# A change to a kernel

A Trainium2 kernel in raw Bass. Each change is traced through the code before it is run; then its result is given, and at the end why.

## The inputs

From the reference program:

~~~python
D_MODEL = 1024
BATCH = 1
SEQ = 512
DEPTH = 1
DEC_BATCH = 8
DEC_SEQ = 8
PAST_LEN = 4096
PAGE_SIZE = 128
H_M = 4
DH_M = D_MODEL // (2 * H_M)
W_M = H_M * DH_M
H_F = 8
DH_F = D_MODEL // (2 * H_F)
W_F = H_F * DH_F
D_MIX = W_M + W_F
N_IN = 4 * W_M + 2 * H_M + 3 * W_F + H_F
D_FF = -(-8 * D_MODEL // (3 * 256)) * 256
CHUNK = 128
Q_BLOCK = 128
FOX_F_BIAS = 4.0
EPS = 1e-6
kernel_name = 'hymba_mlstm_fox_decode_step'
_drawn_inputs = setup_inputs
def setup_inputs(seed: int = 0) -> dict:
    key = jax.random.key(seed)
    ks = jax.random.split(key, 24)
    n_pages = PAST_LEN // PAGE_SIZE
    n_pool = (DEC_BATCH * n_pages * 5) // 4
    nrm = lambda kk, shape, s=1.0: s * jax.random.normal(kk, shape, jnp.float32)
    return {
        'x_prompt': nrm(ks[0], (BATCH, SEQ, D_MODEL)),
        'x_sample': nrm(ks[1], (DEC_BATCH, DEC_SEQ, D_MODEL)),
        'cache_fox_k': nrm(ks[2], (DEPTH, n_pool, PAGE_SIZE, H_F, DH_F)),
        'cache_fox_v': nrm(ks[3], (DEPTH, n_pool, PAGE_SIZE, H_F, DH_F)),
        'cache_fox_logf': jax.nn.log_sigmoid(nrm(ks[4], (DEPTH, n_pool, PAGE_SIZE, H_F)) + FOX_F_BIAS),
        'page_table': jax.random.permutation(ks[5], n_pool)[: DEC_BATCH * n_pages].reshape(DEC_BATCH, n_pages).astype(jnp.int32),
        'state_mlstm_C': nrm(ks[6], (DEPTH, DEC_BATCH, H_M, DH_M, DH_M), 0.5),
        'state_mlstm_n': nrm(ks[7], (DEPTH, DEC_BATCH, H_M, DH_M), 0.5),
        'state_mlstm_m': nrm(ks[8], (DEPTH, DEC_BATCH, H_M)),
        'norm_mix_g': 1.0 + nrm(ks[9], (DEPTH, D_MODEL), 0.01),
        'w_in': nrm(ks[10], (DEPTH, D_MODEL, N_IN), D_MODEL ** -0.5),
        'b_m_igate': nrm(ks[11], (DEPTH, H_M), 0.1),
        'b_m_fgate': jnp.linspace(3.0, 6.0, H_M)[None, :] + nrm(ks[12], (DEPTH, H_M), 0.1),
        'b_f_fgate': FOX_F_BIAS + nrm(ks[13], (DEPTH, H_F), 0.1),
        'mlstm_head_g': 1.0 + nrm(ks[14], (DEPTH, W_M), 0.01),
        'w_out': nrm(ks[15], (DEPTH, D_MIX, D_MODEL), D_MIX ** -0.5),
        'norm_ffn_g': 1.0 + nrm(ks[16], (DEPTH, D_MODEL), 0.01),
        'w_gate': nrm(ks[17], (DEPTH, D_MODEL, D_FF), D_MODEL ** -0.5),
        'w_up': nrm(ks[18], (DEPTH, D_MODEL, D_FF), D_MODEL ** -0.5),
        'w_down': nrm(ks[19], (DEPTH, D_FF, D_MODEL), D_FF ** -0.5),
        'norm_final_g': 1.0 + nrm(ks[20], (D_MODEL,), 0.01),
    }
def setup_inputs(seed=0):
    import zlib
    import numpy as np
    out = dict(_drawn_inputs(seed))
    spreads = {}
    factors = {'cache_fox_logf': 3.644,
     'norm_mix_g': 2.931,
     'mlstm_head_g': 8.0,
     'norm_ffn_g': 8.0,
     'norm_final_g': 5.872}
    for name, (base, spread) in spreads.items():
        noise = np.random.default_rng([zlib.crc32(name.encode()), seed]).standard_normal(out[name].shape)
        drawn = base * np.exp(spread * noise) if base else spread * noise
        out[name] = jnp.asarray(drawn.astype(out[name].dtype))
    for name, factor in factors.items():
        out[name] = (out[name] * factor).astype(out[name].dtype)
    return out
~~~

## The kernel

This version passes the check below. Parts that the changes do not touch are left out, as marked.

~~~python
from contextlib import ExitStack
import numpy as np
import concourse.bass as bass
from concourse import mybir
F32 = mybir.dt.float32
F32R = mybir.dt.float32r
I32 = mybir.dt.int32
ALU = mybir.AluOpType
ACT = mybir.ActivationFunctionType
AX = mybir.AxisListType
P = 128
D = 1024
KT = D // P
SEQ, DB, DS = 512, 8, 8
NS = DB * DS
T = SEQ + NS
TH = T // 2
ST = SEQ // P
HM, DM = 4, 128
HF, DF = 8, 64
NJ = HF // 2
DFF = 2816
FT = DFF // P
PAGES, PAGE = 32, 128
PC = 4
NCH = PAGES // PC
CH = NCH + 1
PAST = PAGES * PAGE
EPS = 1e-6
NEG = -1e30
ROWS_F, ROWS_FF = 32, 64
GR = ROWS_FF + HF
QM, KM, VM, OM, QF, KF, VF = 0, 4, 8, 12, 16, 20, 24
NT_IN = 28
WT = KT * P
WSLOT = 2 * WT
ROUNDS = (12, 10)
U0_OUT = NT_IN
U0_FF = NT_IN + KT
H_AT, X_AT, W_AT = 0, 2 * KT * T, 3 * KT * T
PT_AT = W_AT + 6 * WT
ROWS_AT = PT_AT + NT_IN * T
ACT_AT = W_AT + 6 * WSLOT
STAGE_AT = ACT_AT + 2 * ROUNDS[0] * T
ARENA = STAGE_AT + 2 * T + 448
HALF, OTHER_HALF = range(0, PC // 2), range(PC // 2, PC)
OUT_EARLY = 7
# ... lines 48 to 80 left out
WIDE_COLS = 3 * P + NS + DB + DB * NS + 2 * P + NS
ROW_COLS = HM * P + HF * P + NS + 2 * T
def build(nc, A):
    ctx = ExitStack()
    with ctx:
        def sb(name, shape, dt=F32):
            return ctx.enter_context(nc.sbuf_tensor(name, shape, dt))
        def sem(name):
            return ctx.enter_context(nc.semaphore(name))
        PS = ctx.enter_context(nc.psum_tensor("PS", [P, 8, 512], F32))
# ... lines 91 to 93 left out
        epsc = sb("epsc", [P, 1])
# ... lines 95 to 102 left out
        ones = wide[:, o:o + P]; o += P
# ... lines 104 to 119 left out
        wg = sb("wg", [P, KT, GR])
# ... lines 121 to 145 left out
        def take(words):
            at[0] += words
            assert at[0] <= ARENA, at[0]
            return arena[:, at[0] - words:at[0]]
        def rounded(name, words):
            at[0] += words
            assert at[0] <= ARENA, at[0]
            return nc.alloc_sbuf_tensor_at(name, [P, words], F32R, offset=base + 4 * (at[0] - words))[:, :]
        at[0] = H_AT
        h_hi = rounded("h_hi", KT * T).rearrange("p (k t) -> p k t", k=KT)
        h_lo = rounded("h_lo", KT * T).rearrange("p (k t) -> p k t", k=KT)
# ... lines 157 to 159 left out
        xT = take(KT * T).rearrange("p (k t) -> p k t", k=KT)
        mixT = xT
        at[0] = W_AT
        w_raw_in = [take(WT) for _ in range(2)]
        w_hi_in = [rounded(f"w_hi_in{i}", WT) for i in range(2)]
        w_lo_in = [rounded(f"w_lo_in{i}", WT) for i in range(2)]
        assert at[0] == PT_AT
        PT = take(NT_IN * T).rearrange("p (n t) -> p n t", n=NT_IN)
# ... lines 168 to 174 left out
        sq = take(2 * T).rearrange("p (a t) -> p a t", a=2)
        rb = take(T)
# ... lines 177 to 215 left out
        bias = [take(PAST) for _ in range(2)]
        at[0] = W_AT
        w_raw = [take(WSLOT) for _ in range(2)]
        w_hi = [rounded(f"w_hi{i}", WSLOT) for i in range(2)]
        w_lo = [rounded(f"w_lo{i}", WSLOT) for i in range(2)]
        assert at[0] == ACT_AT
        act_hi = rounded("act_hi", ROUNDS[0] * T).rearrange("p (n t) -> p n t", n=ROUNDS[0])
        act_lo = rounded("act_lo", ROUNDS[0] * T).rearrange("p (n t) -> p n t", n=ROUNDS[0])
        stage = take(2 * T).rearrange("p (a t) -> p a t", a=2)
        bscr = nc.dram_tensor("bias_scratch", [DB, HF, PAST], F32, kind="Internal").ap()
        names = """const_in x_in x_again small_in state_in idx_in lg_in w_in0 w_in1
            k_in0 k_in1 k_in2 k_in3 k_first0 k_first1 k_first2 k_first3
            v_last0 v_last1 v_last2 v_last3 v_in0 v_in1 v_in2 v_in3 bias_in0 bias_in1 bias_out out_dma zeroed
            sq_ready sq_used root_done rinv_done h_ready
# ... lines 230 to 236 left out
            sum_read sum_ready pv_done o_ready ot_done ot_evac
            y_ready y_out passed""".split()
        S = {n: sem(n) for n in names}
        w_in = [S["w_in0"], S["w_in1"]]
        k_in = [S[f"k_in{i}"] for i in range(4)]
        v_in = [S[f"v_in{i}"] for i in range(4)]
        k_first = [S[f"k_first{i}"] for i in range(4)]
        v_last = [S[f"v_last{i}"] for i in range(4)]
        bias_in = [S["bias_in0"], S["bias_in1"]]
        def pair(b):
            return PS[:, b:b + 2, 0:TH]
        def halves(ap):
            return ap.rearrange("p (a t) -> p a t", a=2)
        def stepped(ap, offset, dims):
            return bass.AP(ap.tensor, ap.offset + offset, [ap.ap[0], *dims])
        def hold_here(eng):
            eng.sem_inc(S["passed"], 1)
        def pages(eng, ring, sems, cache, b, c, part=range(PC)):
            hold_here(eng)
            slot = c % 4
            for g in part:
                pg = eng.value_load(ptab[0:1, bass.ds(b * PAGES + c * PC + g, 1)], min_val=0,
                                    max_val=A["npool"] - 1)
                dst = ring[slot][:, g]
                if cache is A["K"]:
                    dst = dst.rearrange("p j k -> p (j k)")
                eng.dma_start(dst, cache[bass.ds(pg, 1), :, :].rearrange("a p n -> p (a n)"))\
                   .then_inc(sems[slot], 16)
        blk = ctx.enter_context(nc.Block())
        @blk.sync
        def _(sp):
            sp.dma_start(xT[:, :, :], A["x"]).then_inc(S["x_in"], 16)
            sp.dma_start(wide[:, :], A["wide"]).then_inc(S["const_in"], 16)
            sp.dma_start(rowc[:, :], A["rows"]).then_inc(S["const_in"], 16)
            sp.dma_start(gains[:, :], A["gains"]).then_inc(S["const_in"], 16)
            sp.dma_start(wg[:, :, :], A["wgate"]).then_inc(S["small_in"], 16)
            sp.dma_start(gbias[:, :], A["gbias"]).then_inc(S["small_in"], 16)
            sp.dma_start(ptab[:, :], A["ptab"]).then_inc(S["small_in"], 16)
            sp.dma_start(mst[:, :], A["m"]).then_inc(S["small_in"], 16)
            sp.dma_start(nst[:, :, :], A["n"]).then_inc(S["small_in"], 16)
            def stream(slots, src, n, words, u0):
                def load(i, s):
                    v = i * 2 + (u0 + s - 1)
                    if not (isinstance(i, int) and v < 1):
                        sp.wait_ge(S["wl_ready"], v)
                    a = src[i * 2 + s] if isinstance(i, int) else \
                        src[bass.ds(i * 2 + s, 1), :, :].rearrange("a p n -> p (a n)")
                    sp.dma_start(slots[s][:, 0:words], a).then_inc(w_in[s], 16)
                for s in range(2):
                    load(0, s)
                with sp.Fori(1, n // 2) as i:
                    for s in range(2):
                        load(i, s)
            stream(w_raw_in, A["win"], NT_IN, WT, 0)
            sp.wait_ge(S["unit_done"], NT_IN)
            sp.dma_start(ctm[:, :, :, :], A["C"]).then_inc(S["state_in"], 16)
            def load_keys(b, c):
                if c >= 4:
                    sp.wait_ge(S["sc_done"], b * CH + c - 3)
                elif not (isinstance(b, int) and b == 0):
                    sp.wait_ge(S["sc_done"], (b - 1) * CH + c + 5)
                pages(sp, kring, k_in, A["K"], b, c, HALF if isinstance(b, int) and b == 0 else range(PC))
            def load_bias(b, par, wait):
                if wait:
                    sp.wait_ge(S["sc_evac"], (b - 1) * CH)
                for h in range(HF):
                    src = bass.AP(bscr.tensor, b * (HF * PAST) + h * PAST, [[0, DS], [1, PAST]])
                    sp.dma_start(bias[par][h * DS:(h + 1) * DS, :], src).then_inc(bias_in[par], 16)
            sp.wait_ge(S["small_in"], 5 * 16)
            sp.wait_ge(S["bias_out"], 8 * 16)
# ... lines 307 to 315 left out
            def batch(b, next_par):
                for c in range(NCH):
                    load_keys(b, c)
                    if c == 3 and next_par is not None:
                        load_bias(b + 1, next_par, True)
# ... lines 321 to 326 left out
            for c in range(NCH):
                sp.wait_ge(S["pv_done"], (DB - 1) * CH + c - 3 if c >= 4 else (DB - 2) * CH + c + 5)
                pages(sp, vring, v_last, A["V"], DB - 1, c, OTHER_HALF)
            sp.wait_ge(S["pv_done"], DB * CH)
            stream(w_raw, A["wout"], KT, WT, U0_OUT)
            sp.wait_ge(S["mixed"], KT)
            sp.dma_start(xT[:, :, :], A["x"]).then_inc(S["x_again"], 16)
            u0 = U0_FF
            for r, n in enumerate(ROUNDS):
                stream(w_raw, A[f"wgu{r}"], n, 2 * WT, u0)
                stream(w_raw, A[f"wdown{r}"], KT, n * P, u0 + n)
                u0 += n + KT
            sp.wait_ge(S["y_ready"], KT)
            sp.dma_start(A["o_y"], y[:, :, :]).then_inc(S["y_out"], 16)
            sp.wait_ge(S["y_out"], 16)
        @blk.gpsimd
        def _(pool):
            nc.gpsimd.memset(epsc[:, :], EPS).then_inc(S["zeroed"], 1)
            nc.gpsimd.memset(ca[:, :], 0.0).then_inc(S["zeroed"], 1)
            nc.gpsimd.memset(qbd[:, :, :, :], 0.0).then_inc(S["zeroed"], 1)
            pool.dma_start(pidx[:, :], A["pidx"]).then_inc(S["idx_in"], 16)
            pool.wait_ge(S["idx_in"], 16)
            pool.wait_ge(S["nh_ready"], KT)
            for half in range(2):
                nc.gpsimd.indirect_dma_start(
                    lg[:, half, :, :].rearrange("p h k -> p (h k)"), None, A["logf"],
                    bass.IndirectOffsetOnAxis(ap=pidx[:, half:half + 1], axis=0)).then_inc(S["lg_in"], 16)
            def split_low(i, s, raw, hi, lo, words, u0):
                u = i * 2 + (u0 + s)
                pool.wait_ge(S["wh_ready"], u + 1)
                nc.gpsimd.tensor_tensor(lo[s][:, 0:words], raw[s][:, 0:words], hi[s][:, 0:words].bitcast(F32),
                                        ALU.subtract).then_inc(S["wl_ready"], 1)
            def split_lows(n, raw, hi, lo, words, u0):
                with pool.Fori(0, n // 2) as i:
                    for s in range(2):
                        split_low(i, s, raw, hi, lo, words, u0)
            split_lows(NT_IN, w_raw_in, w_hi_in, w_lo_in, WT, 0)
            pool.wait_ge(S["page_done"], 1)
            for b in range(DB):
                pool.dma_start(bscr[b].rearrange("h (g k) -> g h k", g=PAGES),
# ... lines 367 to 369 left out
            pool.dma_start(A["o_m"], mout[:, :]).then_inc(S["out_dma"], 16)
            pool.wait_ge(S["tile_evac"], NT_IN)
            pool.dma_start(A["o_kf"], PT[:, KF:KF + NJ, :]).then_inc(S["out_dma"], 16)
            pool.dma_start(A["o_vf"], PT[:, VF:VF + NJ, :]).then_inc(S["out_dma"], 16)
# ... lines 374 to 379 left out
            def queries(b, par):
                if not (isinstance(b, int) and b < 2):
                    pool.wait_ge(S["sc_done"], (b - 1) * CH)
                for p2 in range(2):
                    rows = slice(p2 * DF, p2 * DF + DF)
                    dst = stepped(qbd[rows, par, :, :], p2 * DS, [[NS + 2 * DS, NJ], [1, DS]])
                    nc.gpsimd.tensor_copy(dst, qf_new[rows, :, bass.ds(b * DS, DS)]).then_inc(S["q_ready"], 1)
# ... lines 387 to 396 left out
            def batch(b, par):
                for c in range(NCH):
                    if c >= 4:
                        pool.wait_ge(S["pv_done"], b * CH + c - 3)
                    elif not (isinstance(b, int) and b == 0):
                        pool.wait_ge(S["pv_done"], (b - 1) * CH + c + 5)
                    pages(pool, vring, v_in, A["V"], b, c, HALF if isinstance(b, int) and b == DB - 1 else range(PC))
                    if c == 2 and par is not None:
                        queries(b + 2, par)
# ... lines 406 to 419 left out
        def _(act):
            a = nc.scalar
            def root(n):
                act.wait_ge(S["sq_used"], KT * (n + 1))
                a.activation(halves(rb[:, :]), pair(0), ACT.Sqrt, bias=epsc[:, 0:1], scale=1.0 / D)\
                    .then_inc(S["root_done"], 1)
            act.wait_ge(S["zeroed"], 2)
            root(0)
            def split_high(u, s, raw, hi, words, first=False):
                act.wait_ge(w_in[s], (u - s) * 8 + 16)
                if not first:
                    act.wait_ge(S["unit_done"], u - 1)
                    act.wait_ge(S["wl_ready"], u - 1)
                a.copy(hi[s][:, 0:words], raw[s][:, 0:words]).then_inc(S["wh_ready"], 1)
            def normalised(n):
                for kt in range(KT):
                    act.wait_ge(S["nh_ready"], n * KT + kt + 1)
                    a.copy(h_hi[:, kt, :], sq[:, kt % 2, :]).then_inc(S["nhi_ready"], 1)
            split_high(0, 0, w_raw_in, w_hi_in, WT, True)
            split_high(1, 1, w_raw_in, w_hi_in, WT, True)
# ... lines 440 to 444 left out
            def projected(i, ahead):
                for t in range(4):
                    u = i * 4 + t
                    if t < ahead:
                        split_high(u + 2, t % 2, w_raw_in, w_hi_in, WT)
                    act.wait_ge(S["unit_done"], u + 1)
                    dst = PT[:, bass.ds(u, 1), :].rearrange("p a (g t) -> p (a g) t", g=2)
                    a.copy(dst, pair(2 * t)).then_inc(S["tile_evac"], 1)
# ... lines 453 to 455 left out
            act.wait_ge(S["tile_evac"], NT_IN)
# ... lines 457 to 501 left out
            def fox_biases(h):
                act.wait_ge(S["fb_done"], h + 1)
                if h:
                    act.wait_ge(S["f_max"], ST * h)
                a.copy(ncb, PS[:, 0, :]).then_inc(S["fb_evac"], 1)
# ... lines 507 to 574 left out
            def split_highs(n, words, u0):
                with act.Fori(0, n // 2) as i:
                    for s in range(2):
                        split_high(i * 2 + (u0 + s), s, w_raw, w_hi, words)
# ... lines 579 to 585 left out
                def hidden(i, ahead, u0=u0, f0=f0):
                    for t in range(2):
                        m = i * 2 + t
                        if ahead:
                            split_high(m + (u0 + 2), t, w_raw, w_hi, 2 * WT)
                        act.wait_ge(S["gate_done"], m + (f0 + 1))
                        if not (f0 == 0 and isinstance(i, int) and i == 0):
                            act.wait_ge(S["act_done"], m + (f0 - 1))
                        a.activation(halves(stage[:, t, :]), pair(4 * t), ACT.Silu).then_inc(S["silu_done"], 1)
                        act.wait_ge(S["act_ready"], m + (f0 + 1))
                        a.copy(act_hi[:, bass.ds(m, 1), :].rearrange("p a t -> p (a t)"), stage[:, t, :])\
                            .then_inc(S["act_hi_done"], 1)
# ... lines 598 to 608 left out
        @blk.vector
        def _(dve):
            v = nc.vector
            def norm(n, highs):
                for kt in range(KT):
                    u = n * KT + kt
                    if u >= 2:
                        dve.wait_ge(S["sq_used"], u - 1)
                    v.tensor_tensor(sq[:, kt % 2, :], xT[:, kt, :], xT[:, kt, :], ALU.mult)\
                        .then_inc(S["sq_ready"], 1)
                dve.wait_ge(S["root_done"], n + 1)
                v.reciprocal(rb, rb).then_inc(S["rinv_done"], 1)
                dve.wait_ge(S["rinv_done"], n + 1)
                def scaled(kt, out, done):
                    v.scalar_tensor_tensor(out=out, in0=xT[:, kt, :],
                                           scalar=gains[:, n * KT + kt:n * KT + kt + 1],
                                           in1=rb, op0=ALU.mult, op1=ALU.mult).then_inc(S[done], 1)
                def low_half(kt):
                    dve.wait_ge(S["nhi_ready"], highs + kt + 1)
                    v.tensor_tensor(h_lo[:, kt, :], sq[:, kt % 2, :], h_hi[:, kt, :].bitcast(F32), ALU.subtract)\
                        .then_inc(S["h_ready"], 1)
                if n == 2:
                    for kt in range(KT):
                        scaled(kt, y[:, kt, :], "y_ready")
                    return
                for kt in range(KT):
                    if kt >= 2:
                        low_half(kt - 2)
                        dve.wait_ge(S["h_ready"], n * KT + kt - 1)
                        if n == 0:
                            dve.wait_ge(S["wg_used"], kt - 1)
                    scaled(kt, sq[:, kt % 2, :], "nh_ready")
                low_half(KT - 2)
                low_half(KT - 1)
            dve.wait_ge(S["x_in"], 16)
            dve.wait_ge(S["const_in"], 3 * 16)
            norm(0, 0)
            st = [0]
            def step(ins):
                st[0] += 1
                ins.then_inc(S["gate_step"], 1)
                dve.wait_ge(S["gate_step"], st[0])
            dve.wait_ge(S["small_in"], 5 * 16)
            dve.wait_ge(S["wg_used"], KT)
            v.tensor_scalar(halves(gx), PS[0:GR, 6:8, 0:TH], gbias[:, 0:1], None, ALU.add)\
                .then_inc(S["gate_evac"], 1)
# ... lines 655 to 705 left out
            dve.wait_ge(S["tile_evac"], NT_IN)
# ... lines 707 to 720 left out
            R = ROWS_F + HM
# ... lines 722 to 735 left out
            def mstep(ins):
                mdv[0] += 1
                ins.then_inc(S["mdv"], 1)
                dve.wait_ge(S["mdv"], mdv[0])
            def weigh(h, i):
                n = h * (ST + 1) + i
                rows, w = (P, SEQ - i * P) if i < ST else (NS, NS)
                dve.wait_ge(S["me_ready"], n + 1)
                dve.wait_ge(S["ms_done"], n + 1)
                if n >= 2:
                    dve.wait_ge(S["mnd_done"], n - 1)
                v.tensor_tensor(mstt[0:rows, n % 2, 0:w], PS[0:rows, 4 + n % 2, 0:w], me[0:rows, n % 2, 0:w],
                                ALU.mult).then_inc(S["mst_ready"], 1)
# ... lines 749 to 800 left out
            def fstep(ins):
                fd[0] += 1
                ins.then_inc(S["f_dve"], 1)
                dve.wait_ge(S["f_dve"], fd[0])
# ... lines 805 to 850 left out
            def low_values(b, c):
                for g in (0, 2):
                    dve.wait_ge(S["vh_ready"], b * (2 * NCH) + (2 * c + g // 2 + 2))
                    v.tensor_tensor(v_lo[c % 4][:, g:g + 2, :], vring[c % 4][:, g:g + 2, :],
                                    v_hi[c % 2][:, g:g + 2, :].bitcast(F32), ALU.subtract)\
                        .then_inc(S["vl_ready"], 1)
            def low_probs(b, c):
                rows, g = (P, PC) if c < NCH else (NS, 1)
                dve.wait_ge(S["ph_ready"], b * CH + c + 1)
                v.tensor_tensor(p_t[c % 3][0:rows, 0:g, NS:2 * NS],
                                PS[0:rows, 3 + c % 3, 0:g * NS].rearrange("p (g c) -> p g c", g=g),
                                p_t[c % 3][0:rows, 0:g, 0:NS].bitcast(F32), ALU.subtract)\
                    .then_inc(S["pl_ready"], 1)
# ... lines 864 to 907 left out
            for kt in range(KT):
                dve.wait_ge(S["nhi_ready"], KT + kt + 1)
                v.tensor_tensor(h_lo[:, kt, :], mixT[:, kt, :], h_hi[:, kt, :].bitcast(F32), ALU.subtract)\
                    .then_inc(S["mixed"], 1)
            def residual(per, u0):
                with dve.Fori(0, KT // per) as i:
                    for t in range(per):
                        dve.wait_ge(S["unit_done"], i * per + (u0 + t + 1))
                        dst = xT[:, bass.ds(i * per + t, 1), :].rearrange("p a (g t) -> p (a g) t", g=2)
                        v.tensor_tensor(dst, pair(2 * t), dst, ALU.add).then_inc(S["tile_evac"], 1)
            dve.wait_ge(S["x_again"], 16)
            residual(4, U0_OUT)
            dve.wait_ge(S["tile_evac"], U0_FF)
            norm(1, 2 * KT)
            u0, f0 = U0_FF, 0
            for n in ROUNDS:
                with dve.Fori(0, n // 2) as i:
                    for t in range(2):
                        m = i * 2 + t
                        dve.wait_ge(S["unit_done"], m + (u0 + 1))
                        dve.wait_ge(S["silu_done"], m + (f0 + 1))
                        v.tensor_tensor(halves(stage[:, t, :]), pair(4 * t + 2), halves(stage[:, t, :]), ALU.mult)\
                            .then_inc(S["act_ready"], 1)
                        dve.wait_ge(S["act_hi_done"], m + (f0 + 1))
                        v.tensor_tensor(act_lo[:, bass.ds(m, 1), :].rearrange("p a t -> p (a t)"), stage[:, t, :],
                                        act_hi[:, bass.ds(m, 1), :].rearrange("p a t -> p (a t)").bitcast(F32),
                                        ALU.subtract).then_inc(S["act_done"], 1)
                residual(2, u0 + n)
                u0 += n + KT
                f0 += n
            dve.wait_ge(S["tile_evac"], U0_FF + 2 * KT)
            norm(2, 3 * KT)
        @blk.tensor
        def _(pe):
            mm = nc.tensor.matmul
            def ssq(n):
                for kt in range(KT):
                    pe.wait_ge(S["sq_ready"], n * KT + kt + 1)
                    for g in range(2):
                        last = mm(PS[:, g, 0:TH], ones, sq[:, kt % 2, g * TH:(g + 1) * TH],
                                  start=(kt == 0), stop=(kt == KT - 1))
                    last.then_inc(S["sq_used"], 1)
            def product(bk, hi, lo, x_hi, x_lo, kts):
                for kt in range(kts):
                    for n, (w, x) in enumerate(((hi, x_hi), (hi, x_lo), (lo, x_hi))):
                        for g in range(2):
                            last = mm(PS[:, bk + g, 0:TH], w(kt), x[:, kt, g * TH:(g + 1) * TH],
                                      start=(kt == 0 and n == 0), stop=(kt == kts - 1 and n == 2))
                return last
            def weight_tile(ring, s, n, kts):
                w = ring[s][:, n * kts * P:(n + 1) * kts * P].rearrange("p (k c) -> p k c", k=kts)
                return lambda kt: w[:, kt, :]
            pe.wait_ge(S["const_in"], 3 * 16)
            ssq(0)
            pe.wait_ge(S["small_in"], 5 * 16)
            for kt in range(KT):
                pe.wait_ge(S["nh_ready"], kt + 1)
                for g in range(2):
                    last = mm(PS[0:GR, 6 + g, 0:TH], wg[:, kt, :], sq[:, kt % 2, g * TH:(g + 1) * TH],
                              start=(kt == 0), stop=(kt == KT - 1))
                last.then_inc(S["wg_used"], 1)
            def tiles4(i, hi, lo, u0, first=False):
                for t in range(4):
                    u = i * 4 + (u0 + t)
                    pe.wait_ge(S["wl_ready"], u + 1)
                    if not first:
                        pe.wait_ge(S["tile_evac"], u - 3)
                    elif t == 3:
                        pe.wait_ge(S["gate_evac"], 1)
                    product(2 * t, weight_tile(hi, t % 2, 0, KT), weight_tile(lo, t % 2, 0, KT), h_hi, h_lo, KT)\
                        .then_inc(S["unit_done"], 1)
            pe.wait_ge(S["root_done"], 1)
            pe.wait_ge(S["h_ready"], KT)
            tiles4(0, w_hi_in, w_lo_in, 0, True)
            with pe.Fori(1, NT_IN // 4) as i:
                tiles4(i, w_hi_in, w_lo_in, 0)
            pe.wait_ge(S["tile_evac"], NT_IN)
            pe.wait_ge(S["page_step"], 2)
            mm(PS[:, 5, 0:2 * HF], suffix, pgs[:, :, :].rearrange("p a h -> p (a h)"), start=True, stop=True)\
                .then_inc(S["page_sum"], 1)
            pe.wait_ge(S["qk_scaled"], 2)
            for n in range(3 * (ST + 1)):
# ... lines 990 to 993 left out
                for c in range(4):
                    last = nc.tensor.transpose(PS[0:w, n % 4, c * P:(c + 1) * P], PT[:, t0 + c, i * P:i * P + w],
                                               ident)
                last.then_inc(S["nat_done"], 1)
            R = ROWS_F + HM
            pe.wait_ge(S["rows_act"], 1)
# ... lines 1000 to 1023 left out
                def logits(i):
                    n = h * (ST + 1) + i
                    if i >= 2:
                        pe.wait_ge(S["mst_ready"], n - 1)
                    rows = P if i < ST else NS
                    end = SEQ if i < ST else T
                    mm(PS[0:rows, 4 + n % 2, 0:end - i * P], PT[:, KM + h, i * P:i * P + rows],
                       PT[:, QM + h, i * P:end], start=True, stop=True).then_inc(S["ms_done"], 1)
                def outputs(i):
                    n = h * (ST + 1) + i
                    pe.wait_ge(S["mst_ready"], n + 1)
                    if i < ST:
                        mm(PS[:, 6, i * P:SEQ], vnat[:, i, hc], mstt[:, n % 2, 0:SEQ - i * P],
                           start=(i == 0), stop=(i == ST - 1))
                        mm(PS[:, 7, i * P:SEQ], ones, mstt[:, n % 2, 0:SEQ - i * P],
                           start=(i == 0), stop=(i == ST - 1)).then_inc(S["mnd_done"], 1)
                    else:
                        mm(PS[:, 0, 0:NS], vnat[0:NS, ST, hc], mstt[0:NS, n % 2, 0:NS], start=True, stop=True)
                        mm(PS[:, 1, 0:NS], ones[0:NS, :], mstt[0:NS, n % 2, 0:NS], start=True, stop=True)\
                            .then_inc(S["mnd_done"], 1)
# ... lines 1044 to 1072 left out
            def fox_scores(h):
                rows = slice((h % 2) * DF, (h % 2) * DF + DF)
                if h:
                    pe.wait_ge(S["fb_evac"], h)
                mm(PS[:, 0, :], sel8[:, h * P:(h + 1) * P], ncf[:, 0:SEQ], start=True, stop=True)\
                    .then_inc(S["fb_done"], 1)
                for i in range(ST):
                    if h:
                        pe.wait_ge(S["f_max"], (h - 1) * ST + i + 1)
                    mm(PS[:, 1 + i, 0:(i + 1) * P], PT[rows, QF + h // 2, i * P:(i + 1) * P],
                       PT[rows, KF + h // 2, 0:(i + 1) * P], start=True, stop=True).then_inc(S["fs_done"], 1)
            def fox_outputs(h):
                def turn(j):
                    n = h * ST + j
                    if n >= 2:
                        pe.wait_ge(S["ft_evac"], n - 1)
                    for t in range(j, ST):
                        last = nc.tensor.transpose(PS[:, 5 + j % 2, t * P:(t + 1) * P], pp[:, t, j * P:(j + 1) * P],
                                                   ident)
                    last.then_inc(S["ft_done"], 1)
                def weigh_values(j):
                    pe.wait_ge(S["ft_evac"], h * ST + j + 1)
                    mm(PS[0:DF, 7, j * P:SEQ], fnat[:, j, h * DF:(h + 1) * DF], pts[:, j % 2, j * P:SEQ],
                       start=(j == 0), stop=(j == ST - 1)).then_inc(S["fo_done"], 1)
# ... lines 1097 to 1131 left out
            def turn_probs(b, c):
                pe.wait_ge(S["p_ready"], b * CH + c + 1)
                if not (isinstance(b, int) and b == 0 and c < 3):
                    pe.wait_ge(S["pl_ready"], b * CH + c - 2)
                hold_here(pe)
                for g in range(PC if c < NCH else 1):
                    w = P if c < NCH else NS
                    last = nc.tensor.transpose(PS[0:w, 3 + c % 3, g * NS:(g + 1) * NS],
                                               probs[0:NS, c % 3, g * P:g * P + w], ident[0:NS, 0:NS])
                last.then_inc(S["pt_done"], 1)
# ... lines 1142 to 1155 left out
            def turn_out(b):
                pe.wait_ge(S["o_ready"], b + 1)
                if not (isinstance(b, int) and b == 0):
                    pe.wait_ge(S["ot_evac"], 2 * b)
                for j in range(NJ):
                    last = mm(PS[:, 7, j * NS:(j + 1) * NS], osb[:, j * P:(j + 1) * P], fold, start=True, stop=True)
                last.then_inc(S["ot_done"], 1)
            def sample(b, par, qk, pv, ot):
                for c in range(CH + 2):
                    if qk and c < CH:
                        keys_by_queries(b, par, c)
                    if ot and c == 1:
                        turn_out(b - 2)
                    if pv and 1 <= c <= CH:
                        turn_probs(b - 1, c - 1)
                    if pv and c >= 2:
                        values(b - 1, c - 2)
# ... lines 1173 to 1179 left out
            turn_out(DB - 1)
            pe.wait_ge(S["ot_evac"], 2 * DB)
            pe.wait_ge(S["mixed"], KT)
            with pe.Fori(0, KT // 4) as i:
                tiles4(i, w_hi, w_lo, U0_OUT)
            ssq(1)
            pe.wait_ge(S["h_ready"], 2 * KT)
            u0, f0, down0 = U0_FF, 0, U0_FF
            for n in ROUNDS:
                def hidden(i, u0=u0, f0=f0):
                    for s in range(2):
                        pe.wait_ge(S["wl_ready"], i * 2 + (u0 + s + 1))
                        if f0 or not isinstance(i, int):
                            pe.wait_ge(S["act_ready"], i * 2 + (f0 + s - 1))
                        product(4 * s, weight_tile(w_hi, s, 0, KT), weight_tile(w_lo, s, 0, KT), h_hi, h_lo, KT)\
                            .then_inc(S["gate_done"], 1)
                        product(4 * s + 2, weight_tile(w_hi, s, 1, KT), weight_tile(w_lo, s, 1, KT), h_hi, h_lo, KT)\
                            .then_inc(S["unit_done"], 1)
                pe.wait_ge(S["tile_evac"], down0)
                hidden(0)
                with pe.Fori(1, n // 2) as i:
                    hidden(i)
                f0 += n
                pe.wait_ge(S["act_done"], f0)
                with pe.Fori(0, KT // 2) as i:
                    for s in range(2):
                        pe.wait_ge(S["wl_ready"], i * 2 + (u0 + n + s + 1))
                        pe.wait_ge(S["tile_evac"], i * 2 + (down0 + s - 1))
                        product(2 * s, weight_tile(w_hi, s, 0, n), weight_tile(w_lo, s, 0, n), act_hi, act_lo, n)\
                            .then_inc(S["unit_done"], 1)
                u0 += n + KT
                down0 += KT
            ssq(2)
def kernel(**inputs):
    import concourse.bacc as bacc
    from concourse.bass_utils import run_bass_kernel_spmd
    f = {k: np.asarray(v) for k, v in inputs.items()}
    def tiles(w):
        return w.reshape(w.shape[0] // P, P, w.shape[1]).transpose(1, 0, 2)
    def units(w, width):
        k, n = w.shape
        return w.reshape(k // P, P, n // width, width).transpose(2, 1, 0, 3).reshape(n // width, P, -1)
    w_in = f["w_in"][0]
    g0, f0 = 4 * HM * DM, 4 * HM * DM + 2 * HM
# ... lines 1224 to 1257 left out
    first = 0
# ... lines 1259 to 1268 left out
    A = {k: nc.dram_tensor("in_" + k, a.shape, mybir.dt.from_np(a.dtype), kind="ExternalInput").ap()
         for k, a in arrays.items()}
    for k, s in outs.items():
        A[k] = nc.dram_tensor(k, s, F32, kind="ExternalOutput").ap()
# ... lines 1273 to 1275 left out
    def tokens(a):
        a = a.transpose(2, 1, 0).reshape(T, -1)
        return a[:SEQ], a[SEQ:].reshape(DB, DS, -1)
# ... lines 1279 to 1290 left out
~~~

## The check

Each version is built for the chip and then run in the instruction-level simulator with its race detector on. The run must end, and the outputs must be finite and agree with the reference within bounds. A version can fail by a data race, a semaphore race, a deadlock, NaN or inf, wrong values, a read of memory that it has not written, or a refusal by the build. The simulator fills memory that was never written with NaN and refuses most reads of bytes that still belong to an earlier tile. The race detector takes semaphore waits and drains, with what follows from them, as order. Queue order serves between TensorE's matmuls and transposes, except in the row-tile case below; on another engine it does not order a compute instruction's write after an earlier compute instruction's read, whatever the distance. It also counts as data races, when nothing orders them, two engines on one PSUM bank and 32-partition quadrant, reads included; two matmuls from different row tiles of one tiling mode into one bank and quadrant; and two Pool instructions in which different Q7 cores both read or both write the same 16 partitions, the cores being counted from each operand's start partition. A wait on an engine's compute instruction covers its earlier compute instructions. Most reads of SBUF or PSUM bytes last written under another tensor's name are refused, padding included.

## Change 1, to the kernel above

~~~diff
--- before.py
+++ after.py
@@ -223,7 +223,7 @@
         act_lo = rounded("act_lo", ROUNDS[0] * T).rearrange("p (n t) -> p n t", n=ROUNDS[0])
         stage = take(2 * T).rearrange("p (a t) -> p a t", a=2)
         bscr = nc.dram_tensor("bias_scratch", [DB, HF, PAST], F32, kind="Internal").ap()
-        names = """const_in x_in x_again small_in state_in idx_in lg_in w_in0 w_in1
+        names = """const_in x_in0 x_in1 x_in2 x_in3 x_again small_in state_in idx_in lg_in w_in0 w_in1
             k_in0 k_in1 k_in2 k_in3 k_first0 k_first1 k_first2 k_first3
             v_last0 v_last1 v_last2 v_last3 v_in0 v_in1 v_in2 v_in3 bias_in0 bias_in1 bias_out out_dma zeroed
             sq_ready sq_used root_done rinv_done h_ready
@@ -237,6 +237,7 @@
             sum_read sum_ready pv_done o_ready ot_done ot_evac
             y_ready y_out passed""".split()
         S = {n: sem(n) for n in names}
+        x_in = [S[f"x_in{i}"] for i in range(4)]
         w_in = [S["w_in0"], S["w_in1"]]
         k_in = [S[f"k_in{i}"] for i in range(4)]
         v_in = [S[f"v_in{i}"] for i in range(4)]
@@ -265,7 +266,8 @@
         blk = ctx.enter_context(nc.Block())
         @blk.sync
         def _(sp):
-            sp.dma_start(xT[:, :, :], A["x"]).then_inc(S["x_in"], 16)
+            for i in range(4):
+                sp.dma_start(xT[:, 2 * i:2 * i + 2, :], A["x"][:, 2 * i:2 * i + 2, :]).then_inc(x_in[i], 16)
             sp.dma_start(wide[:, :], A["wide"]).then_inc(S["const_in"], 16)
             sp.dma_start(rowc[:, :], A["rows"]).then_inc(S["const_in"], 16)
             sp.dma_start(gains[:, :], A["gains"]).then_inc(S["const_in"], 16)
@@ -336,9 +338,10 @@
                 stream(w_raw, A[f"wgu{r}"], n, 2 * WT, u0)
                 stream(w_raw, A[f"wdown{r}"], KT, n * P, u0 + n)
                 u0 += n + KT
-            sp.wait_ge(S["y_ready"], KT)
-            sp.dma_start(A["o_y"], y[:, :, :]).then_inc(S["y_out"], 16)
-            sp.wait_ge(S["y_out"], 16)
+            for kt in range(KT):
+                sp.wait_ge(S["y_ready"], kt + 1)
+                sp.dma_start(A["o_y"][:, kt, :], y[:, kt, :]).then_inc(S["y_out"], 16)
+            sp.wait_ge(S["y_out"], KT * 16)
         @blk.gpsimd
         def _(pool):
             nc.gpsimd.memset(epsc[:, :], EPS).then_inc(S["zeroed"], 1)
@@ -346,21 +349,23 @@
             nc.gpsimd.memset(qbd[:, :, :, :], 0.0).then_inc(S["zeroed"], 1)
             pool.dma_start(pidx[:, :], A["pidx"]).then_inc(S["idx_in"], 16)
             pool.wait_ge(S["idx_in"], 16)
+            def split_low(i, s, raw, hi, lo, words, u0):
+                u = i * 2 + (u0 + s)
+                pool.wait_ge(S["wh_ready"], u + 1)
+                nc.gpsimd.tensor_tensor(lo[s][:, 0:words], raw[s][:, 0:words], hi[s][:, 0:words].bitcast(F32),
+                                        ALU.subtract).then_inc(S["wl_ready"], 1)
+            def split_lows(n, raw, hi, lo, words, u0, first=0):
+                with pool.Fori(first, n // 2) as i:
+                    for s in range(2):
+                        split_low(i, s, raw, hi, lo, words, u0)
+            for s in range(2):
+                split_low(0, s, w_raw_in, w_hi_in, w_lo_in, WT, 0)
             pool.wait_ge(S["nh_ready"], KT)
             for half in range(2):
                 nc.gpsimd.indirect_dma_start(
                     lg[:, half, :, :].rearrange("p h k -> p (h k)"), None, A["logf"],
                     bass.IndirectOffsetOnAxis(ap=pidx[:, half:half + 1], axis=0)).then_inc(S["lg_in"], 16)
-            def split_low(i, s, raw, hi, lo, words, u0):
-                u = i * 2 + (u0 + s)
-                pool.wait_ge(S["wh_ready"], u + 1)
-                nc.gpsimd.tensor_tensor(lo[s][:, 0:words], raw[s][:, 0:words], hi[s][:, 0:words].bitcast(F32),
-                                        ALU.subtract).then_inc(S["wl_ready"], 1)
-            def split_lows(n, raw, hi, lo, words, u0):
-                with pool.Fori(0, n // 2) as i:
-                    for s in range(2):
-                        split_low(i, s, raw, hi, lo, words, u0)
-            split_lows(NT_IN, w_raw_in, w_hi_in, w_lo_in, WT, 0)
+            split_lows(NT_IN, w_raw_in, w_hi_in, w_lo_in, WT, 0, first=1)
             pool.wait_ge(S["page_done"], 1)
             for b in range(DB):
                 pool.dma_start(bscr[b].rearrange("h (g k) -> g h k", g=PAGES),
@@ -421,7 +426,7 @@
             a = nc.scalar
             def root(n):
                 act.wait_ge(S["sq_used"], KT * (n + 1))
-                a.activation(halves(rb[:, :]), pair(0), ACT.Sqrt, bias=epsc[:, 0:1], scale=1.0 / D)\
+                a.activation(halves(rb[:, :]), pair(4), ACT.Sqrt, bias=epsc[:, 0:1], scale=1.0 / D)\
                     .then_inc(S["root_done"], 1)
             act.wait_ge(S["zeroed"], 2)
             root(0)
@@ -609,13 +614,12 @@
         @blk.vector
         def _(dve):
             v = nc.vector
+            def square(kt, u, t):
+                if not (isinstance(u, int) and u < 2):
+                    dve.wait_ge(S["sq_used"], u - 1)
+                x_tile = xT[:, bass.ds(kt, 1), :].rearrange("p a t -> p (a t)")
+                v.tensor_tensor(stage[:, t, :], x_tile, x_tile, ALU.mult).then_inc(S["sq_ready"], 1)
             def norm(n, highs):
-                for kt in range(KT):
-                    u = n * KT + kt
-                    if u >= 2:
-                        dve.wait_ge(S["sq_used"], u - 1)
-                    v.tensor_tensor(sq[:, kt % 2, :], xT[:, kt, :], xT[:, kt, :], ALU.mult)\
-                        .then_inc(S["sq_ready"], 1)
                 dve.wait_ge(S["root_done"], n + 1)
                 v.reciprocal(rb, rb).then_inc(S["rinv_done"], 1)
                 dve.wait_ge(S["rinv_done"], n + 1)
@@ -640,7 +644,10 @@
                     scaled(kt, sq[:, kt % 2, :], "nh_ready")
                 low_half(KT - 2)
                 low_half(KT - 1)
-            dve.wait_ge(S["x_in"], 16)
+            for kt in range(KT):
+                if kt % 2 == 0:
+                    dve.wait_ge(x_in[kt // 2], 16)
+                square(kt, kt, kt % 2)
             dve.wait_ge(S["const_in"], 3 * 16)
             norm(0, 0)
             st = [0]
@@ -909,18 +916,21 @@
                 dve.wait_ge(S["nhi_ready"], KT + kt + 1)
                 v.tensor_tensor(h_lo[:, kt, :], mixT[:, kt, :], h_hi[:, kt, :].bitcast(F32), ALU.subtract)\
                     .then_inc(S["mixed"], 1)
-            def residual(per, u0):
-                with dve.Fori(0, KT // per) as i:
-                    for t in range(per):
-                        dve.wait_ge(S["unit_done"], i * per + (u0 + t + 1))
-                        dst = xT[:, bass.ds(i * per + t, 1), :].rearrange("p a (g t) -> p (a g) t", g=2)
+            def residual(u0, evacuated, squares=None):
+                with dve.Fori(0, KT // 2) as i:
+                    for t in range(2):
+                        dve.wait_ge(S["unit_done"], i * 2 + (u0 + t + 1))
+                        dst = xT[:, bass.ds(i * 2 + t, 1), :].rearrange("p a (g t) -> p (a g) t", g=2)
                         v.tensor_tensor(dst, pair(2 * t), dst, ALU.add).then_inc(S["tile_evac"], 1)
+                        if squares is not None:
+                            dve.wait_ge(S["tile_evac"], i * 2 + (evacuated + t + 1))
+                            square(i * 2 + t, i * 2 + (squares * KT + t), t)
             dve.wait_ge(S["x_again"], 16)
-            residual(4, U0_OUT)
+            residual(U0_OUT, U0_OUT, squares=1)
             dve.wait_ge(S["tile_evac"], U0_FF)
             norm(1, 2 * KT)
             u0, f0 = U0_FF, 0
-            for n in ROUNDS:
+            for r, n in enumerate(ROUNDS):
                 with dve.Fori(0, n // 2) as i:
                     for t in range(2):
                         m = i * 2 + t
@@ -932,7 +942,7 @@
                         v.tensor_tensor(act_lo[:, bass.ds(m, 1), :].rearrange("p a t -> p (a t)"), stage[:, t, :],
                                         act_hi[:, bass.ds(m, 1), :].rearrange("p a t -> p (a t)").bitcast(F32),
                                         ALU.subtract).then_inc(S["act_done"], 1)
-                residual(2, u0 + n)
+                residual(u0 + n, U0_FF + r * KT, squares=2 if n == ROUNDS[-1] else None)
                 u0 += n + KT
                 f0 += n
             dve.wait_ge(S["tile_evac"], U0_FF + 2 * KT)
@@ -940,47 +950,58 @@
         @blk.tensor
         def _(pe):
             mm = nc.tensor.matmul
-            def ssq(n):
-                for kt in range(KT):
-                    pe.wait_ge(S["sq_ready"], n * KT + kt + 1)
+            def ssq(n, kt, t):
+                pe.wait_ge(S["sq_ready"], kt + (n * KT + 1))
+                for g in range(2):
+                    last = mm(PS[:, 4 + g, 0:TH], ones, stage[:, t, g * TH:(g + 1) * TH],
+                              start=(isinstance(kt, int) and kt == 0), stop=(isinstance(kt, int) and kt == KT - 1))
+                last.then_inc(S["sq_used"], 1)
+            def product_step(bk, hi, lo, x_hi, x_lo, kt, kts):
+                for n, (w, x) in enumerate(((hi, x_hi), (hi, x_lo), (lo, x_hi))):
                     for g in range(2):
-                        last = mm(PS[:, g, 0:TH], ones, sq[:, kt % 2, g * TH:(g + 1) * TH],
-                                  start=(kt == 0), stop=(kt == KT - 1))
-                    last.then_inc(S["sq_used"], 1)
+                        last = mm(PS[:, bk + g, 0:TH], w(kt), x[:, kt, g * TH:(g + 1) * TH],
+                                  start=(kt == 0 and n == 0), stop=(kt == kts - 1 and n == 2))
+                return last
             def product(bk, hi, lo, x_hi, x_lo, kts):
                 for kt in range(kts):
-                    for n, (w, x) in enumerate(((hi, x_hi), (hi, x_lo), (lo, x_hi))):
-                        for g in range(2):
-                            last = mm(PS[:, bk + g, 0:TH], w(kt), x[:, kt, g * TH:(g + 1) * TH],
-                                      start=(kt == 0 and n == 0), stop=(kt == kts - 1 and n == 2))
+                    last = product_step(bk, hi, lo, x_hi, x_lo, kt, kts)
                 return last
             def weight_tile(ring, s, n, kts):
                 w = ring[s][:, n * kts * P:(n + 1) * kts * P].rearrange("p (k c) -> p k c", k=kts)
                 return lambda kt: w[:, kt, :]
             pe.wait_ge(S["const_in"], 3 * 16)
-            ssq(0)
+            for kt in range(KT):
+                ssq(0, kt, kt % 2)
             pe.wait_ge(S["small_in"], 5 * 16)
-            for kt in range(KT):
-                pe.wait_ge(S["nh_ready"], kt + 1)
-                for g in range(2):
-                    last = mm(PS[0:GR, 6 + g, 0:TH], wg[:, kt, :], sq[:, kt % 2, g * TH:(g + 1) * TH],
-                              start=(kt == 0), stop=(kt == KT - 1))
-                last.then_inc(S["wg_used"], 1)
-            def tiles4(i, hi, lo, u0, first=False):
-                for t in range(4):
-                    u = i * 4 + (u0 + t)
+            for kt in range(KT + 2):
+                if kt < KT:
+                    pe.wait_ge(S["nh_ready"], kt + 1)
+                    for g in range(2):
+                        last = mm(PS[0:GR, 6 + g, 0:TH], wg[:, kt, :], sq[:, kt % 2, g * TH:(g + 1) * TH],
+                                  start=(kt == 0), stop=(kt == KT - 1))
+                    last.then_inc(S["wg_used"], 1)
+                if kt >= 2:
+                    if kt == 2:
+                        pe.wait_ge(S["wl_ready"], 2)
+                    pe.wait_ge(S["h_ready"], kt - 1)
+                    for t in range(2):
+                        last = product_step(2 * t, weight_tile(w_hi_in, t, 0, KT), weight_tile(w_lo_in, t, 0, KT),
+                                            h_hi, h_lo, kt - 2, KT)
+                        if kt - 2 == KT - 1:
+                            last.then_inc(S["unit_done"], 1)
+            def projected(i, first=False):
+                for t in range(2 if first else 0, 4):
+                    u = i * 4 + t
                     pe.wait_ge(S["wl_ready"], u + 1)
                     if not first:
                         pe.wait_ge(S["tile_evac"], u - 3)
                     elif t == 3:
                         pe.wait_ge(S["gate_evac"], 1)
-                    product(2 * t, weight_tile(hi, t % 2, 0, KT), weight_tile(lo, t % 2, 0, KT), h_hi, h_lo, KT)\
-                        .then_inc(S["unit_done"], 1)
-            pe.wait_ge(S["root_done"], 1)
-            pe.wait_ge(S["h_ready"], KT)
-            tiles4(0, w_hi_in, w_lo_in, 0, True)
+                    product(2 * t, weight_tile(w_hi_in, t % 2, 0, KT), weight_tile(w_lo_in, t % 2, 0, KT),
+                            h_hi, h_lo, KT).then_inc(S["unit_done"], 1)
+            projected(0, True)
             with pe.Fori(1, NT_IN // 4) as i:
-                tiles4(i, w_hi_in, w_lo_in, 0)
+                projected(i)
             pe.wait_ge(S["tile_evac"], NT_IN)
             pe.wait_ge(S["page_step"], 2)
             mm(PS[:, 5, 0:2 * HF], suffix, pgs[:, :, :].rearrange("p a h -> p (a h)"), start=True, stop=True)\
@@ -1180,36 +1201,46 @@
             turn_out(DB - 1)
             pe.wait_ge(S["ot_evac"], 2 * DB)
             pe.wait_ge(S["mixed"], KT)
-            with pe.Fori(0, KT // 4) as i:
-                tiles4(i, w_hi, w_lo, U0_OUT)
-            ssq(1)
-            pe.wait_ge(S["h_ready"], 2 * KT)
+            def model_tiles(u0, evacuated, x_hi, x_lo, kts, squares=None):
+                def two(i):
+                    for s in range(2):
+                        pe.wait_ge(S["wl_ready"], i * 2 + (u0 + s + 1))
+                        pe.wait_ge(S["tile_evac"], i * 2 + (evacuated + s - 1))
+                        product(2 * s, weight_tile(w_hi, s, 0, kts), weight_tile(w_lo, s, 0, kts), x_hi, x_lo, kts)\
+                            .then_inc(S["unit_done"], 1)
+                        if squares is not None and not (isinstance(i, int) and s == 0):
+                            ssq(squares, i * 2 + (s - 1), 1 - s)
+                two(0)
+                with pe.Fori(1, KT // 2) as i:
+                    two(i)
+                if squares is not None:
+                    ssq(squares, KT - 1, 1)
+            model_tiles(U0_OUT, U0_OUT, h_hi, h_lo, KT, squares=1)
             u0, f0, down0 = U0_FF, 0, U0_FF
             for n in ROUNDS:
                 def hidden(i, u0=u0, f0=f0):
                     for s in range(2):
+                        first = f0 == 0 and isinstance(i, int)
                         pe.wait_ge(S["wl_ready"], i * 2 + (u0 + s + 1))
-                        if f0 or not isinstance(i, int):
+                        if not first:
                             pe.wait_ge(S["act_ready"], i * 2 + (f0 + s - 1))
-                        product(4 * s, weight_tile(w_hi, s, 0, KT), weight_tile(w_lo, s, 0, KT), h_hi, h_lo, KT)\
-                            .then_inc(S["gate_done"], 1)
-                        product(4 * s + 2, weight_tile(w_hi, s, 1, KT), weight_tile(w_lo, s, 1, KT), h_hi, h_lo, KT)\
-                            .then_inc(S["unit_done"], 1)
+                        for kt in range(KT):
+                            if first and s == 0:
+                                pe.wait_ge(S["h_ready"], KT + kt + 1)
+                            for t in range(2):
+                                last = product_step(4 * s + 2 * t, weight_tile(w_hi, s, t, KT),
+                                                    weight_tile(w_lo, s, t, KT), h_hi, h_lo, kt, KT)
+                                if kt == KT - 1:
+                                    last.then_inc(S[("gate_done", "unit_done")[t]], 1)
                 pe.wait_ge(S["tile_evac"], down0)
                 hidden(0)
                 with pe.Fori(1, n // 2) as i:
                     hidden(i)
                 f0 += n
                 pe.wait_ge(S["act_done"], f0)
-                with pe.Fori(0, KT // 2) as i:
-                    for s in range(2):
-                        pe.wait_ge(S["wl_ready"], i * 2 + (u0 + n + s + 1))
-                        pe.wait_ge(S["tile_evac"], i * 2 + (down0 + s - 1))
-                        product(2 * s, weight_tile(w_hi, s, 0, n), weight_tile(w_lo, s, 0, n), act_hi, act_lo, n)\
-                            .then_inc(S["unit_done"], 1)
+                model_tiles(u0 + n, down0, act_hi, act_lo, n, squares=2 if n == ROUNDS[-1] else None)
                 u0 += n + KT
                 down0 += KT
-            ssq(2)
 def kernel(**inputs):
     import concourse.bacc as bacc
     from concourse.bass_utils import run_bass_kernel_spmd
~~~

### Trace

1. The hunks in order.
- Names and `x_in` list: `x_in` becomes four semaphores.
- SP: four loads of two `xT` tiles each; `o_y` leaves in eight DMAs on `y_out`.
- Pool: units 0 and 1 of `split_low` move ahead of the `nh_ready` wait; the loop starts at 1.
- ACT: `root` reads `pair(4)` instead of `pair(0)`.
- DVE: squares go to `stage` through `square`, outside `norm`; `residual` takes two tiles per trip and can square.
- PE: `ssq` moves to banks 4 and 5 and reads `stage`; units 0 and 1 interleave with the gate matmuls; `tiles4` becomes `projected` and `model_tiles`; `hidden` interleaves gate and up.

2. Loads. Does each square see its x? DVE waits `x_in[kt // 2]` at kt 0, 2, 4, 6, and load i fills tiles 2i and 2i+1. Each semaphore has one DMA, so 16 means landed, as the Trainium skill's DMA page requires. `ones` is guarded on PE by `const_in` at 48.

3. Where is `stage`? H_AT=0, X_AT=9216, W_AT=13824, PT_AT=19968, ROWS_AT=36096, ACT_AT=26112, STAGE_AT=39936, ending at 41088; ARENA is 41536. In the input phase it is above PT and inside the region holding the gate rows, whose takes are left out. Suppose it overlaps `sq` or `rb`. `rb` is written by ACT after `sq_used` >= 8(n+1), when every `ssq` has read `stage`. `sq` is written by `scaled` after `root_done`. Both orders hold, and all are arena bytes under one name.

4. First squares. u=0,1 have no wait; u=2 waits `sq_used` >= 1, so square 0 is consumed before slot 0 is rewritten; u=7 waits 6, covering square 5. PE reads `stage[:, kt % 2]` after `sq_ready` >= kt+1. start at kt 0, stop at kt 7.

5. Does the gate/projection interleave deadlock? ACT does `root(0)`, then `split_high(0)` and `(1)`, needing only weight DMAs. Pool then raises `wl_ready` to 2 before waiting on `nh_ready`. PE trip 2 waits `nh_ready` 3, issues the gate matmul, then waits `wl_ready` 2 and `h_ready` 1. DVE did `low_half(0)` before `scaled(2)`, which needed `wg_used` 1, already given by trip 0. Middle trip 5: `nh_ready` 6, `h_ready` 4; DVE before `scaled(5)` did `low_half(3)`, and needed `wg_used` 4. Trips 8 and 9 want `h_ready` 7 and 8, from the closing `low_half` calls. `low_half` needs `nhi_ready`, from ACT's `normalised` (its call is in left-out lines). No cycle.

6. Banks there. Units 0 and 1 use 0-1 and 2-3, gates 6-7: separate zero regions, so interleaved groups do not clear each other's bits, by the skill's PSUM page. `unit_done` rises only at kt 7, once per unit. `projected(0, True)` runs t=2 on banks 4-5, which ACT read in `root(0)`. The removed `root_done` wait is covered: PE waited `nh_ready`, DVE incremented it after `root_done`. t=3 on banks 6-7 waits `gate_evac`. Unit 2 needs `wl_ready` 3, whose split waits `unit_done` 1. Later u=4 waits `tile_evac` 1; u=27 waits 24.

7. Pool move. The early `split_low` calls write `w_lo_in`, whose first reader is PE after `wl_ready` 2. The remaining loop covers i=1..13, total 28 increments. Could the indirect `lg` load newly collide? It still waits `nh_ready` 8, and units 0 and 1 formerly followed it with no DMA wait between, so their footprints had to be disjoint. All operands are SBUF, legal for Pool.

8. `model_tiles` for w_out: m=0 waits `wl_ready` 29 and `tile_evac` 27; m=2 waits `tile_evac` 29, tile 0 evacuated from banks 0-1; m=7 waits 34, tile 5 evacuated. DVE reads `pair(2 * t)`, t the parity, matching `2 * s`. Earlier readers of banks 0-5 are followed by `mixed` 8; some attention lines are left out.

9. Square pipeline. DVE m: add, `tile_evac` to 29+m, waits for exactly that, so the same-engine RAW on `xT` is closed. Then it waits `sq_used` >= 7+m, meaning squares through m-2 used. PE issues product m, then `ssq` of m-1. For m=2 DVE needs `ssq(0)`, issued after product 1; that product needs only `tile_evac` 28. For m=7 it needs `ssq(5)`, issued after product 6, which wants tile 4 evacuated. No cycle. Parity: s=1 gives kt=2i slot 0; s=0 gives kt=2i-1 slot 1; the tail gives kt=7 slot 1. start is true only at integer kt 0, from `two(0)`; loop values are symbolic and give False; the tail gives stop. `sq_ready` wants kt+9, right.

10. Is `stage` free in the w_out phase? The first square follows `unit_done` 29, which follows `mixed` and the end of attention. The exact attention buffers at 39936 are left out, but their consumers feed that chain.

11. `root(1)` reads banks 4-5 after `sq_used` 16. Next PE write there is hidden(0), s=1, behind s=0's `h_ready` 9..16 waits, each following `root_done` 2. Banks 0-3 wait `tile_evac` 36. ACT rewrites `h_hi` only after `nh_ready`, which follows DVE's `tile_evac` 36 and so all w_out products.

12. Interleaved hidden: the step at kt 7 raises `gate_done` for t=0, `unit_done` for t=1. Silu reads `pair(4 * t)`, DVE `pair(4 * t + 2)`; m=2 waits `act_ready` 1, so both pairs are read. Round 1 starts with `act_ready` 11. The split of unit u+2 waits `unit_done`, after both streams of unit u. Silu's first `stage` write follows `gate_done` 1, after `h_ready` 16, hence after any `sq` or `rb` reader.

13. Final squares: r=1 gives evacuated 44, u = 16+m, waiting `sq_used` 15+m. Does square 0 overwrite `stage` while DVE's own `act_lo` subtraction reads it? Queue order is not enough, but `unit_done` for that tile follows PE's `act_done` 22, which covers the subtraction. Banks 4-5 last held gate outputs; `act_done` covers their silu reads. In round 0 squares=None, so counts stay 16, then 24.

14. xT WAR: square(1) of tile m reads `xT`, round 0's residual rewrites it; the path `sq_ready`, PE, `unit_done` orders them. Norm(1)'s `scaled` reads go through `h_ready`.

15. Output: DMA kt waits `y_ready` kt+1 and reads only `y[kt]`; the sole wait on `y_out` is the full 128, so no partial count is trusted.

16. Weighing. No step leaves a fault. The riskiest access is the last phase's square into `stage` after the DVE's own read; `pe.wait_ge(S["act_done"], f0)` with `dve.wait_ge(S["unit_done"], ...)` closes it. Residual risk lies in the hidden attention and allocation lines. The forecast is a pass.

Verdict before the run: it passes the check (chance of passing: 84 in 100).

### Result

The version deadlocked.

~~~text
DeadlockException: Deadlock detected!
simulate(): machine quiescent with 14 timeline(s) still parked — deadlock:
  Core 0: SP waits for PL, PL waits for ACT, ACT waits for PE, PE waits for DVE, DVE waits for SP.
  The program has branches, so an instruction said to be still to come may never run.
  Core 0: SP is stuck at I-14081 (FusedRegOps, just before kernel.py:286): wl_ready (Sem155) is 32 and must be >= 33. PL I-6989 (TensorTensor, kernel.py:355) adds 1 on each pass of its loop, and PL is stuck in that loop at I-6989; 9 more instructions would add to it.
  Core 0: PL is stuck at I-6989 (TensorTensor, kernel.py:355): wh_ready (Sem154) is 32 and must be >= 33. ACT I-7872 (TensorCopy, kernel.py:438) adds 1 on each pass of its loop, and ACT is stuck in that loop at I-7871; 17 more instructions would add to it.
  Core 0: ACT is stuck at I-7871 (EventSemaphore, just before kernel.py:438): unit_done (Sem147) is 30 and must be >= 31. PE I-12106 (Matmult, kernel.py:962) would add 1, but comes 53 instructions after I-12044, where PE is stuck; 17 more instructions would add to it.
  Core 0: PE is stuck at I-12044 (Matmult, kernel.py:956): sq_ready (Sem133) is 8 and must be >= 9. DVE I-9629 (TensorTensor, kernel.py:621) would add 1, but comes 6 instructions after I-9607, where DVE is stuck; 3 more instruc
~~~

## Trying a fix

The message, cut in DVE's line, shows a ring through the w_out phase. SP waits for `wl_ready` 33, so it is at `load(3, 0)`: 6 + 28 - 1. Pool's low split of unit 32 needs `wh_ready` 33; ACT's high split needs `unit_done` 31. PE finished units 28 and 29, then stopped in `ssq(1, 0, 0)` on `sq_ready` 9. That square follows DVE's wait for `x_again`, whose load SP issues only after the whole `wout` stream. The old `tiles4` completed four products without a residual, enough for SP's last wait, `wl_ready` 34; the new `ssq` in `two(0)` stops after two. Step 9 left SP out. A repair must issue the reload before `load(1, 0)`, yet after `mixed`, because `mixT` is `xT`. Waiting before the first two loads could block ACT in left-out lines.

~~~diff
--- before.py
+++ after.py
@@ -287,4 +287,7 @@
                 for s in range(2):
                     load(0, s)
+                if u0 == U0_OUT:
+                    sp.wait_ge(S["mixed"], KT)
+                    sp.dma_start(xT[:, :, :], A["x"]).then_inc(S["x_again"], 16)
                 with sp.Fori(1, n // 2) as i:
                     for s in range(2):
@@ -332,6 +335,4 @@
             sp.wait_ge(S["pv_done"], DB * CH)
             stream(w_raw, A["wout"], KT, WT, U0_OUT)
-            sp.wait_ge(S["mixed"], KT)
-            sp.dma_start(xT[:, :, :], A["x"]).then_inc(S["x_again"], 16)
             u0 = U0_FF
             for r, n in enumerate(ROUNDS):
~~~

PE makes no w_out product before `mixed` 8, so `mixed` can depend on no weight load beyond units 28 and 29, both issued before the new wait. The reload then needs no later product, and DVE can feed the squares. The `mixed` guard on `xT` and every semaphore total stay. The remaining risk is a hidden later reader of `mixT`, or a fault in the final phases that the deadlock concealed; a pass is likely. Chance of passing: 87 in 100.

The patched version passed the check.

The run confirms that the reload's place closed the ring; a chip did not run the patched version. The patch cures the fault and keeps the change. One clause is too strong: "must issue the reload before `load(1, 0)`". Loads up to `load(2, 1)` wait for at most `wl_ready` 32, which was reached, so before `load(3, 0)` also serves, with the loop split. The message is cut in PE's line, not in DVE's: a line for DVE is not shown, and its wait for `x_again` is read from "DVE waits for SP" and the printed code. Given up: SP may no longer issue the loads of units 30 and 31 before `mixed`; whether it did so earlier rests on left-out lines.

## Why change 1 failed

A queue that waits in order must not hold a DMA behind loads whose progress needs that DMA; the rule follows from SP's program order and the printed waits. Before the change, four bank pairs protected these lines: units 28 to 31 needed only `tile_evac` 25 to 28. With two pairs, m=2 needs `tile_evac` 29, which alone would stop PE. By the code's own waits a chip would hang too, on every schedule (not run).

The trace in hindsight. Step 9's "No cycle" followed PE and DVE only and took DVE to be already running. The wait directly before `residual(U0_OUT, U0_OUT, squares=1)` ties DVE to SP, and no step visited it.

Step 8 had the needed number, "m=2 waits `tile_evac` 29", but did not ask who supplies the 29th evacuation while SP is still streaming. The printed lines `v = i * 2 + (u0 + s - 1)` and `act.wait_ge(S["unit_done"], u - 1)` would have shown how much PE progress the last two loads need.

Step 16's "No step leaves a fault" rested on this gap. Placing the residual risk in hidden attention and allocation lines was mistaken too, as every wait in the cycle is printed. The `sq_used` values in steps 9 and 13 hold.

To carry over. When a change cuts the PSUM bank pairs that PE may fill before evacuation, or adds a PE wait on DVE, recount how far `unit_done` can run ahead. Compare that with what the weight loads queued on SP before the DMA that DVE awaits require.
